# A change to a kernel

A Trainium2 kernel in Tile. Each change is traced through the code before it is run; then its result is given, and at the end why.

## The inputs

From the reference program:

~~~python
D_MODEL = 1024
BATCH = 1
SEQ = 2048
DEPTH = 2
DEC_BATCH = 1
DEC_SEQ = 64
PAST_LEN = 256
CHUNK = 64
HEAD_DIM = 64
N_HEADS_A = 16
N_KV_A = 2
WINDOW_A = 128
PAST_CHUNKS_A = WINDOW_A // CHUNK
N_HEADS_B = 16
PAST_CHUNKS_B = 8
REL_CLIP_B = 128
T5_BUCKETS = 32
T5_MAX_DIST = 128
WIDTH_A = N_HEADS_A * HEAD_DIM
WIDTH_B = N_HEADS_B * HEAD_DIM
IN_A = 2 * WIDTH_A + 2 * N_KV_A * HEAD_DIM
IN_B = 2 * WIDTH_B + 2 * N_HEADS_B * HEAD_DIM
EPS = 1e-6
NEG_INF = -1e30
kernel_name = 'hybrid_streaming_swa_sink_chunkband_step'
_drawn_inputs = setup_inputs
def setup_inputs(seed: int = 0) -> dict:
    key = jax.random.key(seed)
    ks = jax.random.split(key, 20)
    f32 = jnp.float32
    la = min(WINDOW_A, PAST_LEN)
    lb = min(PAST_CHUNKS_B * CHUNK, PAST_LEN)
    nrm = lambda k, shape, s=1.0: (jax.random.normal(k, shape, f32) * s).astype(f32)
    return {
        'x_prompt': nrm(ks[0], (BATCH, SEQ, D_MODEL)),
        'x_sample': nrm(ks[1], (DEC_BATCH, DEC_SEQ, D_MODEL)),
        'cache_k_a': nrm(ks[2], (DEC_BATCH, la, N_KV_A, HEAD_DIM)),
        'cache_v_a': nrm(ks[3], (DEC_BATCH, la, N_KV_A, HEAD_DIM)),
        'cache_k_b': nrm(ks[4], (DEC_BATCH, lb, N_HEADS_B, HEAD_DIM)),
        'cache_v_b': nrm(ks[5], (DEC_BATCH, lb, N_HEADS_B, HEAD_DIM)),
        't5_table': nrm(ks[6], (T5_BUCKETS, N_HEADS_A), 0.3),
        'norm_a': 1.0 + nrm(ks[7], (D_MODEL,), 0.02),
        'w_in_a': nrm(ks[8], (D_MODEL, IN_A), D_MODEL ** -0.5),
        'q_norm_a': 1.0 + nrm(ks[9], (HEAD_DIM,), 0.02),
        'k_norm_a': 1.0 + nrm(ks[10], (HEAD_DIM,), 0.02),
        'sinks_a': nrm(ks[11], (N_HEADS_A,), 0.5),
        'w_out_a': nrm(ks[12], (WIDTH_A, D_MODEL), WIDTH_A ** -0.5),
        'norm_b': 1.0 + nrm(ks[13], (D_MODEL,), 0.02),
        'w_in_b': nrm(ks[14], (D_MODEL, IN_B), D_MODEL ** -0.5),
        'q_norm_b': 1.0 + nrm(ks[15], (HEAD_DIM,), 0.02),
        'k_norm_b': 1.0 + nrm(ks[16], (HEAD_DIM,), 0.02),
        'rel_bias_b': nrm(ks[17], (N_HEADS_B, 2 * REL_CLIP_B + 1), 0.3),
        'w_out_b': nrm(ks[18], (WIDTH_B, D_MODEL), WIDTH_B ** -0.5),
    }
def setup_inputs(seed=0):
    import zlib
    import numpy as np
    out = dict(_drawn_inputs(seed))
    spreads = {}
    factors = {'t5_table': 2.804,
     'norm_a': 2.834,
     'q_norm_a': 8.0,
     'sinks_a': 64.0,
     'norm_b': 2.726,
     'q_norm_b': 8.0,
     'rel_bias_b': 4.377}
    for name, (base, spread) in spreads.items():
        noise = np.random.default_rng([zlib.crc32(name.encode()), seed]).standard_normal(out[name].shape)
        drawn = base * np.exp(spread * noise) if base else spread * noise
        out[name] = __import__('jax').numpy.asarray(drawn.astype(out[name].dtype))
    for name, factor in factors.items():
        out[name] = (out[name] * factor).astype(out[name].dtype)
    return out
~~~

## The kernel

This version passes the check below. Parts that the changes do not touch are left out, as marked.

~~~python
import math
from contextlib import ExitStack
import concourse.bass as bass
import concourse.tile as tile
from concourse import mybir
from concourse.masks import make_identity
from concourse._compat import with_exitstack
F32 = mybir.dt.float32
F32R = mybir.dt.float32r
AF = mybir.ActivationFunctionType
ALU = mybir.AluOpType
AX = mybir.AxisListType
P = 128
D = 1024
KC = 8
SEQ = 2048
TS = 64
TOK = SEQ + TS
UT = 256
NU = SEQ // UT
NT = SEQ // P
NO = 8
OT = TOK // NO
HD = 64
CA = 128
CB = 256
EPS = 1e-6
BIG = 1e30
VL = 383
WB = 3
XB = 3
XR = 5
XN = 7
EARLY = 3
MORE = 4.7
WN = 15
WP = 5
AVG_A = 5.02
AL, AP_ = 0.7, 4
BL, BP_ = 1.8, 4
FR = 0.6
KEEP = [1, 1] + [0] * (NU - 1)
PACE_B = 2.45
PACE_S = 2.9
QY = 1
QS = 0
NS = 4
DT = 256
ATTENTION = {
    "p", "ph", "pl", "q1", "G", "gt", "o1", "pa", "pb", "sq", "f", "nm", "sm", "VT", "VS",
}
AHEAD = 2
# ... lines 53 to 86 left out
):
    nc = tc.nc
    cp = ctx.enter_context(tc.tile_pool(name="cp", bufs=1))
    sb = ctx.enter_context(tc.tile_pool(name="sb", bufs=2))
    attention = ExitStack()
    at = attention.enter_context(tc.tile_pool(name="at", bufs=1, reuse_waits="tile"))
    pp = ctx.enter_context(tc.tile_pool(name="pp", bufs=2, space=bass.MemoryType.PSUM))
    dr = ctx.enter_context(tc.tile_pool(name="dr", bufs=1, space=bass.MemoryType.DRAM))
    uid = [0]
    def const(shape, name, dt=F32):
        return cp.tile(shape, dt, tag=name, name=name)
    def t(tag, shape, bufs=2, dt=F32):
        uid[0] += 1
        pool = at if tag in ATTENTION else sb
        return pool.tile(shape, dt, tag=tag, name=f"{tag}_{uid[0]}", bufs=bufs)
    def lasting(shape, name, dt=F32):
        return at.tile(shape, dt, tag=name, name=name, bufs=1)
    def psum(tag, cols, bufs, pool=None):
        uid[0] += 1
        return (pool or pp).tile([P, cols], F32, tag=tag, name=f"{tag}_{uid[0]}", bufs=bufs)
# ... lines 107 to 127 left out
    held = {}
    def constants():
        load(qkg, qk_gain)
        load(sink, sinks.partition_broadcast(P))
        load(tab[:32], t5_table)
        held["oh"] = oh = t("row", [P, VL], 2)
        load(oh[:32, :VL], t5_onehot)
        load(kgr, k_gain_row.partition_broadcast(P))
        nc.vector.tensor_scalar(qsc, qkg[:, 0:2], -1.0, 1.0, op0=ALU.mult, op1=ALU.mult)
        nc.vector.tensor_scalar(ksc, qkg[:, 2:4], HD ** 0.5, 1.0, op0=ALU.mult, op1=ALU.mult)
        nc.vector.tensor_scalar(nsink, sink, -1.0, 1.0, op0=ALU.mult, op1=ALU.mult)
        nc.vector.tensor_scalar(kgr, kgr, HD ** 0.5, 1.0, op0=ALU.mult, op1=ALU.mult)
    vec = dr.tile([2, 16, VL], F32, tag="vec", name="vec")
    skew = dr.tile([2, 16, P, VL], F32, tag="skew", name="skew")
    def behind(x, anchor):
        tc.add_manual_dep(
            x, anchor.name,
            mybir.DependencyInfo(mybir.DependencyClass.NoSync, mybir.DependencyReason.DATA),
            reason="order",
        )
    def bias_vectors_a():
        oh = held["oh"]
        ps = psum("tp", 512, 1)
        nc.tensor.matmul(ps[:16, :VL], tab[:32, :16], oh[:32, :VL], start=True, stop=True)
        held["va"] = va = t("row", [P, VL], 2)
        nc.vector.tensor_scalar(va[:16, :VL], ps[:16, :VL], -1.0, 1.0, op0=ALU.mult, op1=ALU.mult)
    def bias_vectors_b():
        held["vb"] = vb = t("res", [P, 2 * OT], 2)
        vr = t("res", [P, 2 * OT], 2)
        load(vr[:16, :257], rel_rev)
        nc.vector.memset(vb[:16, 0:127], 0.0)
        nc.vector.tensor_scalar(
            vb[:16, 127:383], vr[:16, 0:256], vr[:16, 0:1], -1.0, op0=ALU.subtract, op1=ALU.mult
        )
    def keep(layer):
        store(vec[layer], held[("va", "vb")[layer]][:16, :VL])
    def spread(layer, q):
        for h in range(4 * q, 4 * q + 4):
            row = t("row", [P, VL], 2)
            ld = load(row, vec[layer, h].partition_broadcast(P))
            st = store(skew[layer, h], row)
            if layer or q:
                behind(ld.ins, held["last"])
                behind(st.ins, held["last"])
    BT = lasting([P, 3 * 640], "BT")
# ... lines 173 to 202 left out
    def copy_caches(i):
        dst, src, n = (
            (ka_s, ck_a_rows[0], 64), (va_s, ck_a_rows[1], 64),
            (kb_s, ck_b_rows[0], 192), (vb_s, ck_b_rows[1], 192),
        )[i]
        behind(store(dst[0:n, :], src[64 : 64 + n, :]).ins, held["last"])
# ... lines 209 to 211 left out
    og = [dr.tile([P, KC, TOK], F32, tag=n, name=n) for n in ("oga", "ogb")]
    x1 = dr.tile([P, KC, TOK], F32, tag="x1", name="x1")
    xs = dr.tile([P, 2 * KC * TOK], F32, tag="xsa", name="xsa")
    xo = dr.tile([P, 4 * NU + 1, 8 * P], F32, tag="xo", name="xo")
    class Item:
        pass
    class Background:
        def __init__(self):
            self.queue, self.anchors, self.cost, self.lazy = [], {}, 0.0, False
        def put(self, cost, fn, urgent=False, lazy=False):
            it = Item()
            it.fn, it.cost, it.urgent = fn, cost, urgent
            if urgent:
                self.queue.insert(sum(q.urgent for q in self.queue), it)
            else:
                self.queue.append(it)
            self.cost += cost
            if not (self.lazy or lazy):
                self.run(it)
            return it
        def anchor(self, *instructions):
            for r in instructions:
                self.anchors[r.ins.engine] = r.ins
        def run(self, it):
            if it.fn is None:
                return
            fn, it.fn = it.fn, None
            self.queue.remove(it)
            self.cost -= it.cost
            traced = nc.cur_bb.bb.instructions
            start = len(traced)
            fn()
            for x in traced[start:]:
                a = self.anchors.get(x.engine)
                if a is not None and self.lazy:
                    tc.add_manual_dep(
                        x, a.name,
                        mybir.DependencyInfo(mybir.DependencyClass.NoSync, mybir.DependencyReason.DATA),
                        reason="background",
                    )
        def drain(self, budget):
            while self.queue and budget > 0:
                budget -= self.queue[0].cost
                self.run(self.queue[0])
        def share(self, least, parts):
            self.drain(max(least, self.cost / parts))
    bg = Background()
    def load_weights(g, *specs, small=-1):
        chunks, raws = [], []
        for src, C in specs:
            J = 512 // C
# ... lines 263 to 265 left out
        def fetch():
            c = len(raws)
            if c < len(chunks):
                src, C, J, _ = chunks[c]
                if spare and c % 2 and c > WB:
                    raw = t("p", [P, 640], 3)[:, :512]
                else:
                    raw = t("wraw", [P, 512], WB)
                rv = raw.rearrange("p (k c) -> p k c", k=J)
                held["w"] = load(rv, src).ins
                raws.append(rv)
        def split(i, w):
            def fn():
                _, C, J, k0 = chunks[i]
                rv = raws[i]
                if i == small:
                    w.h, w.l = ([t("ev", [P, 256], 4, F32R) for _ in range(2)] for _ in range(2))
                    for e in range(2):
                        split_to(w.h[e], w.l[e], rv[:, 0, 256 * e : 256 * e + 256])
                    fetch()
                    return
                w.h = wh = t("wh", [P, J, C], WN, F32R)
                w.l = wl = t("wl", [P, J, C], WN, F32R)
                if g is None:
                    nc.scalar.copy(wh, rv)
                    nc.vector.tensor_tensor(wl, rv, wh.bitcast(F32), op=ALU.subtract)
                else:
                    for j in range(J):
                        s = gain[:, g, k0 + j : k0 + j + 1]
                        r = nc.scalar.activation(wh[:, j, :], rv[:, j, :], AF.Identity, scale=s)
                        if C == 256:
                            held["wh"] = r.ins
                        nc.vector.scalar_tensor_tensor(
                            wl[:, j, :], rv[:, j, :], s, wh[:, j, :].bitcast(F32),
                            op0=ALU.mult, op1=ALU.subtract,
                        )
                fetch()
# ... lines 303 to 311 left out
        def emit(m=len(chunks)):
            while len(raws) < min(WB + spare, len(chunks)):
                fetch()
            for _ in range(min(m, len(todo))):
                i, w = todo.pop(0)
                w.item = bg.put(0.66, split(i, w), lazy=filler.n > 0)
        return ws, fetch, emit
    def weights_of(w, k):
        wt, j = w[k]
        bg.run(wt.item)
        return wt.h[:, j, :], wt.l[:, j, :]
    def weight_columns(w, k, c0, n):
        wt, j = w[k]
        bg.run(wt.item)
        if isinstance(wt.h, list):
            return tuple(a[c0 // 256][:, c0 % 256 : c0 % 256 + n] for a in (wt.h, wt.l))
        return tuple(a[:, j, c0 : c0 + n] for a in (wt.h, wt.l))
    def parts_of(xx, T, joint):
        if joint:
            return xx[:, : 4 * T].rearrange("p (k s) -> p k s", k=2), None
        v = xx[:, : 4 * T].rearrange("p (e k s) -> p e k s", e=2, k=2)
        return v[:, 0], v[:, 1]
    def load_act(src, o, T, squares=False, joint=False, lead=None, cache=None, cached=False):
# ... lines 335 to 337 left out
        def kept(c):
            return cache[:, o * 2 * KC + 4 * c * T : o * 2 * KC + 4 * (c + 1) * T]
        if cached:
            for c in range(4):
                xx = t("xx", [P, 4 * OT], XN, F32R)
                held["last"] = load(xx[:, : 4 * T].bitcast(F32), kept(c)).ins
                x.parts.append(parts_of(xx, T, joint))
            return x
        def fetch():
            c = len(raws)
            if c < 4:
                raw = t("xraw", [P, 2 * OT], XR)
                rv = raw[:, : 2 * T].rearrange("p (k s) -> p k s", k=2)
                held["last"] = load(rv, src[:, 2 * c : 2 * c + 2, o : o + T]).ins
                raws.append(rv)
        def split(c):
            def fn():
                if len(raws) <= c:
                    bg.run(x.squares[c - XB])
                rv = raws[c]
                xx = t("xx", [P, 4 * OT], XN, F32R)
                xh, xl = parts = parts_of(xx, T, joint)
                if joint:
                    nc.scalar.copy(xh[:, :, :T], rv)
                    nc.gpsimd.tensor_tensor(xh[:, :, T:], rv, xh[:, :, :T].bitcast(F32), op=ALU.subtract)
                else:
                    nc.scalar.copy(xh, rv)
                    nc.gpsimd.tensor_tensor(xl, rv, xh.bitcast(F32), op=ALU.subtract)
                x.parts.append(parts)
                if cache is not None:
                    store(kept(c), xx[:, : 4 * T].bitcast(F32))
                if not squares:
                    fetch()
            return fn
        def square(c):
            def fn():
                s2 = t("res", [P, 2 * OT], 2)[:, : 2 * T].rearrange("p (k s) -> p k s", k=2)
                sq = nc.scalar.activation(s2, raws[c], AF.Square)
                if lead is not None and c > 0:
                    behind(sq.ins, held["wh"])
                part = t("ev", [P, 256], 4)[:, : 2 * T if joint else T]
                nc.vector.tensor_tensor(part[:, :T], s2[:, 0], s2[:, 1], op=ALU.add)
                if x.sum:
                    nc.vector.tensor_tensor(x.sum[0][:, :T], x.sum[0][:, :T], part[:, :T], op=ALU.add)
                else:
                    x.sum.append(part)
                if joint and c == 3:
                    nc.vector.tensor_copy(x.sum[0][:, T:], x.sum[0][:, :T])
                fetch()
            return fn
        for _ in range(XB):
            fetch()
            if lead is not None:
                lead()
        for c in range(4):
            x.items.append(bg.put(0.52, split(c), lazy=lead is not None and c == 3))
            if squares:
                x.squares.append(bg.put(0.7, square(c), lazy=lead is not None and c > 0))
        return x
    rr = [const([P, NT + 1], f"rms{l}") for l in range(2)]
    kept = {}
    def sums_of(t0, n):
        u = t0 // UT
        if u not in kept:
            if u < 4:
                kept[u] = t("ev", [P, 256], 4)
            elif u < 6:
                kept[u] = t("row", [P, VL], 2)
            else:
                kept[u] = BT[:, 512 + UT * (u - 6) :]
        return kept[u][:, t0 % UT : t0 % UT + n]
    def add_squares(half, m, o, rv):
        s2 = [t("pa", [P, 384], 4)[:, :OT] for _ in range(2)]
        for k in range(2):
            nc.scalar.activation(s2[k], rv[:, k], AF.Square)
        def fn():
            if half or m == 3:
                nc.vector.tensor_tensor(s2[0], s2[0], s2[1], op=ALU.add)
            cut = (o // UT + 1) * UT
            for t0, t1 in ((o, cut), (cut, o + OT)):
                a, b = (s2[k][:, t0 - o : t1 - o] for k in range(2))
                acc = sums_of(t0, t1 - t0)
                if half or m == 3:
                    b = acc
                nc.vector.tensor_tensor(acc, a, b, op=ALU.add)
                if half == 1 and m == 3 and t0 == SEQ:
                    nc.vector.tensor_copy(sums_of(TOK, TS), sums_of(SEQ, TS))
        return fn
    def scales_of(t0, t1):
        ps = psum("o", 512, 1)
        w = t1 - t0
        for i in range(w):
            tok = (t0 + i) * P
            nc.tensor.matmul(ps[:, 2 * i : 2 * i + 2], sums_of(tok, P), ones, start=True, stop=True)
        v = t("f", [P, 16], 3)[:, :w]
        nc.vector.tensor_scalar(
            v, ps[:, : 2 * w].rearrange("p (i e) -> p i e", e=2)[:, :, 0], 1.0 / D, EPS, op0=ALU.mult, op1=ALU.add
        )
        nc.gpsimd.tensor_tensor(rr[1][:, t0:t1], v, mhalf[:, :w], op=ALU.pow)
    def token_scales(layer, unit, x, ps):
# ... lines 438 to 441 left out
        _, T, tiles = unit
        for i, (tt, t0, n) in enumerate(tiles):
            nc.tensor.matmul(ps[:, 2 * i : 2 * i + 2], part[:, i * P : (i + 1) * P], ones, start=True, stop=True)
        v = t("ms", [P, 4])
        w = len(tiles)
# ... lines 447 to 457 left out
        _, T, tiles = unit
# ... lines 459 to 477 left out
    def project_b(e, n, xc, w, res):
        ps = psum("pj", 512, 2)
        for k in range(KC):
            wh, wl = weights_of(w, k)
            if n < P:
                xk = xc.joint[:, k]
                if k == 0:
                    nc.tensor.matmul(ps, xk, wh, start=True, stop=False)
                nc.tensor.matmul(ps[:n], xk[:, :n], wl, start=False, stop=False)
                if k > 0:
# ... lines 488 to 499 left out
    SLOT = {n: i for i, n in enumerate(("A11", "A12", "A21", "A22"))}
    def operand(xx):
        v = xx[:, : 8 * P].rearrange("p (e k s) -> p e k s", e=2, k=4)
        return v[:, 0], v[:, 1]
    def load_b(unit, hp):
        u, T, tiles = unit
        x = Item()
        x.op, x.items = {}, []
        def cached(n, i):
            xx = t("xx", [P, 4 * OT], XN, F32R)
            held["last"] = load(xx[:, : 8 * P].bitcast(F32), xo[:, i]).ins
            return xx
        def split(xx, xh, xl, rv, i):
            nc.scalar.copy(xh, rv)
            nc.gpsimd.tensor_tensor(xl, rv, xh.bitcast(F32), op=ALU.subtract)
            store(xo[:, i], xx[:, : 8 * P].bitcast(F32))
        if T == TS:
# ... lines 517 to 519 left out
            raw = t("xraw", [P, 2 * OT], XR)[:, :512].rearrange("p (k s) -> p k s", k=8)
            held["last"] = load(raw, x1[:, :, SEQ:TOK]).ins
            def fn():
                xx = t("xx", [P, 4 * OT], XN, F32R)
                x.joint = v = xx[:, : 8 * P].rearrange("p (k s) -> p k s", k=8)
                split(xx, v[:, :, :TS], v[:, :, TS:], raw, 4 * NU)
            x.items.append(bg.put(0.52, fn))
            return x
        names = ("A11", "A12", "A21", "A22")
        raw = {}
        def raws():
            for e in range(2):
                for i in range(2):
                    r = t("xraw", [P, 2 * OT], XR)[:, :512].rearrange("p (k s) -> p k s", k=4)
                    held["last"] = load(r, x1[:, 4 * i : 4 * i + 4, u * UT + e * P : u * UT + e * P + P]).ins
                    raw["A%d%d" % (e + 1, i + 1)] = r
        def part(n, src):
            def fn():
                xx = t("xx", [P, 4 * OT], XN, F32R)
                xh, xl = operand(xx)
                split(xx, xh, xl, raw[src], 4 * u + SLOT[n])
                x.op[n] = xh, xl
            return fn
        if hp == 0:
            raws()
            x.items = [bg.put(0.52, part(n, n)) for n in names]
        else:
            for n in names:
                x.op[n] = operand(cached(n, 4 * u + SLOT[n]))
        return x
    def project(tile_, xc, w, C, res, ps=None):
        tt, t0, n = tile_
        ps = ps or psum("pj", 512, 2)
        for k in range(KC):
            wh, wl = weights_of(w, k)
            xh, xl = xc.parts[k // 2]
            if xl is None:
                if k == 0:
                    nc.tensor.matmul(ps[:, :C], xh[:, k % 2, :], wh, start=True, stop=False)
                nc.tensor.matmul(ps[:n, :C], xh[:, k % 2, :n], wl, start=False, stop=False)
                if k > 0:
# ... lines 561 to 592 left out
    def head_norm(n, src, whole=False):
        H = src.shape[1] // HD
        f = []
        def squares_whole():
            sq = t("sq", [P, 256], 2)
            f.append(t("f", [P, 16], 3)[:, :4])
            fv = f[0][:n, :H]
            nc.scalar.activation(sq[:n, : H * HD], src, AF.Square)
            nc.vector.tensor_reduce(fv, sq[:n, : H * HD].rearrange("p (h d) -> p h d", d=HD), axis=AX.X, op=ALU.add)
            nc.vector.tensor_scalar(fv, fv, HD * EPS, 1.0, op0=ALU.add, op1=ALU.mult)
            nc.gpsimd.tensor_tensor(fv, fv, mhalf[:n, :H], op=ALU.pow)
        def squares():
            sq = t("sq", [P, 256], 2)
            f.append(t("f", [P, 16], 3)[:, :4])
            fv = f[0][:n, :H]
            for h in range(H):
                c = slice(h * HD, (h + 1) * HD)
                nc.vector.tensor_tensor_reduce(
                    out=sq[:n, c], in0=src[:, c], in1=src[:, c], op0=ALU.mult, op1=ALU.add,
                    scale=1.0, scalar=HD * EPS, accum_out=fv[:, h : h + 1],
                )
            nc.gpsimd.tensor_tensor(fv, fv, mhalf[:n, :H], op=ALU.pow)
        def scale():
            fv = f[0][:n, :H]
            sv = src.rearrange("p (h d) -> p h d", d=HD)
            nc.vector.tensor_tensor(sv, sv, fv.unsqueeze(2).to_broadcast([n, H, HD]), op=ALU.mult)
        return [bg.put(0.15 * H, squares_whole if whole else squares, True), bg.put(0.1 * H, scale, True)]
    def gate(n, g):
        def fn():
            W = g.shape[1]
            e = t("sq", [P, 256], 2)
            nc.scalar.activation(e[:n, :W], g, AF.Tanh, scale=0.5)
            nc.vector.scalar_tensor_tensor(g, e[:n, :W], 1.0, g, op0=ALU.add, op1=ALU.mult)
        return [bg.put(0.3, fn)]
    def split_v(n, src, vt):
        sv = src.rearrange("p (h d) -> p h d", d=HD)
        nc.scalar.copy(vt[:n, :, 0:HD], sv)
        nc.gpsimd.tensor_tensor(vt[:n, :, HD:P], sv, vt[:n, :, 0:HD].bitcast(F32), op=ALU.subtract)
    def store_kv(layer, n, kn, v, kdst, vdst):
        def fn():
            ko = t("sq", [P, 256], 2)[:, : 2 * HD]
            nc.gpsimd.tensor_tensor(ko[:n], kn, kgr[:n, layer, :], op=ALU.mult)
            store(kdst, ko[:n])
            store(vdst, v)
        return bg.put(0.1, fn)
    KA = lasting([P, SEQ], "KA", F32R)
    KB = lasting([P, SEQ], "KB", F32R)
    VT = t("VT", [P, NT, 2, P], 1, F32R)
    KSA = lasting([P, CB + TS], "KSA", F32R)
    KSB = lasting([P, CB + TS], "KSB", F32R)
    VS = t("VS", [P, 3, 2, P], 1, F32R)
    def value_tiles():
        if "VB" not in held:
            held["VB"] = t("VT", [P, NT, 2 * HD], 1), t("VS", [P, 3, 2 * HD], 1)
        return held["VB"]
    def split_to(dst_hi, dst_lo, src, scale=None):
        if scale is None:
            a = nc.scalar.copy(dst_hi, src)
            b = nc.vector.tensor_tensor(dst_lo, src, dst_hi.bitcast(F32), op=ALU.subtract)
        else:
            a = nc.scalar.activation(dst_hi, src, AF.Identity, scale=scale)
            b = nc.vector.scalar_tensor_tensor(
                dst_lo, src, scale, dst_hi.bitcast(F32), op0=ALU.mult, op1=ALU.subtract
            )
        return a, b
# ... lines 658 to 676 left out
    def transpose(out, in_):
        n = in_.shape[0]
        nc.tensor.transpose(out, in_, ident[:n, :n])
# ... lines 680 to 682 left out
    def zero(x):
        nc.gpsimd.memset(x.bitcast(F32), 0.0)
    for q in Q2:
        zero(q[64:128])
    def low_queries():
        turn[0] += 1
        return Q2[turn[0] % 2]
    class Filler:
        def __init__(self):
            self.jobs, self.n, self.gen, self.done, self.total = [], -1, None, 0.0, 0.0
            self.attending = False
        def add(self, prefetch, weights, gen, early=True):
            j = Item()
            j.prefetch, j.weights, j.gen, j.early = prefetch, weights, gen, early
            self.jobs.append(j)
        def step(self):
# ... lines 699 to 722 left out
            if not self.attending:
                bg.drain(FR * c)
            return True
        def to(self, mark):
            while self.done < mark - 0.01 and self.step():
                pass
    filler = Filler()
    finished = {}
    def layer_a():
# ... lines 732 to 734 left out
        def add_unit(qd, place, unit):
# ... lines 736 to 742 left out
            def prefetch():
                lead = None
                if qd == 0 and u == 0:
                    (st.wkv, st.w[0]), lead, st.emit[0] = load_weights(0, (w_kv_a, 256), (w_qg_a[0], 512))
                cache = None if qd < KEEP[u] else xs
                sums = qd == 0 and u < 2
                if qd == 0 and u > 1:
                    row_scales(unit)
                st.x[qd, u] = x = load_act(x0, u * UT, T, sums, T == TS, lead, cache, qd > KEEP[u])
                if qd == 0 and u == 0:
                    constants()
                return x
            def weights(*m):
                if qd not in st.emit:
                    (st.w[qd],), _, st.emit[qd] = load_weights(0, (w_qg_a[qd], 512))
                st.emit[qd](*m)
                if qd == 0:
                    for q in st.x[0, 0].squares:
                        bg.run(q)
            def take_kv(it, ps):
                tt, t0, n = it.tile
                last = u == NU
                it.kv = pr = evacuate(0, tt, n, ps, 256, 0)
                kn, v = pr[:n, 0:128], pr[:n, 128:256]
                split_v(n, v, VS[:, 1] if last else VT[:, tt])
                it.knorm = head_norm(n, kn)
                if last:
                    it.knorm.append(store_kv(0, n, kn, v, ka_s[64:128, :], va_s[64:128, :]))
                elif tt == NT - 1:
                    it.knorm.append(store_kv(0, n, kn, v, ka_p, va_p))
            def take_qg(it, ps):
                tt, t0, n = it.tile
                it.pr, it.gate = evacuate(0, tt, n, ps, 512, 256)
                it.todo += head_norm(n, it.pr[:n, 0:256]) + gate(n, it.gate[:n])
                it.ready = True
            def both(gens):
                left, c = list(gens), [0.0] * len(gens)
                while left:
                    for g in list(left):
                        try:
                            yield next(g)
                        except StopIteration as e:
                            c[left.index(g)] = e.value
                            left.remove(g)
                return c
# ... lines 788 to 882 left out
        def queries(it, tp):
            n = it.tile[2]
            it.q1 = q1 = t("q1", [P, 4, P], 2, F32R)
            it.q2 = q2 = low_queries().rearrange("p (h s) -> p h s", h=4)
            d1 = [q1.rearrange("p (j e) s -> p j e s", e=2)[:, :, hh, :n] for hh in range(2)]
            d2 = [q2.rearrange("p (j e) s -> p j e s", e=2)[0:64, :, hh, :n] for hh in range(2)]
            src = [tp[r].rearrange("p (j s) -> p j s", j=2) for r in halves]
            for hh, rows in enumerate(halves):
                nc.scalar.activation(d1[hh][rows], src[hh], AF.Identity, scale=qsc[rows, 0:1])
            it.todo = []
            it.low = d1, d2, src
        def lows(it):
            d1, d2, src = it.low
            for hh, rows in enumerate(halves):
                nc.vector.scalar_tensor_tensor(
                    d2[hh], src[hh], qsc[rows, 0:1], d1[hh][rows].bitcast(F32),
                    op0=ALU.mult, op1=ALU.subtract,
                )
            for hh, rows in enumerate(halves):
                nc.vector.tensor_copy(d1[hh][halves[1 - hh]], d1[hh][rows].bitcast(F32))
        def scores(it):
# ... lines 904 to 914 left out
            K = (KA, KB)[kv]
            if u == NU:
                K = (KSA, KSB)[kv]
# ... lines 918 to 927 left out
            for h in range(4):
                if h % 2 == 0:
                    S = psum_a("sa", 512, 4)
                    Sv += [S[:, 0:256], S[:, 256:512]]
                nc.tensor.matmul(Sv[h][:n, :nk], it.q1[:, h, :n], keys_, start=True, stop=False)
                nc.tensor.matmul(Sv[h][:n, :nk], it.q2[:, h, :n], keys_, start=False, stop=True)
            it.nm = nm = t("nm", [P, 4], 3)
            it.sm = sm = t("sm", [P, 4], 3)
# ... lines 936 to 961 left out
        def values(it):
# ... lines 963 to 967 left out
            for c, (vt, kn) in enumerate(it.vts):
                PT = psum_a("sa", 512, 4)
# ... lines 970 to 975 left out
        def outputs(it):
# ... lines 977 to 979 left out
            O = psum("o", 512, 1)
# ... lines 981 to 992 left out
        def pipeline():
            N = len(items)
# ... lines 995 to 1018 left out
    def gate_t(GT, n):
        J = GT.shape[1]
        gt = t("gt", [P, 256], 1)
        gtv = gt[:, : J * n].rearrange("p (j s) -> p j s", j=J)
        nc.scalar.activation(gtv, GT, AF.Identity, scale=0.5)
        return gtv
    def finish_pairs(Ov, gtv, n, dst):
        J = gtv.shape[1]
        o1 = t("o1", [P, 256])
        o1v = o1[:, : J * n].rearrange("p (j s) -> p j s", j=J)
        for hh, rows in enumerate(halves):
            nc.scalar.copy(o1v[rows], Ov[64:128, :, hh, :])
        for hh, rows in enumerate(halves):
            nc.vector.tensor_tensor(o1v[rows], Ov[0:64, :, hh, :], o1v[rows], op=ALU.add)
        nc.gpsimd.tensor_tensor(o1v, gtv, o1v, op=ALU.mult)
        store(dst, o1v)
    def layer_b():
# ... lines 1036 to 1038 left out
        def add_unit(hp, unit):
# ... lines 1040 to 1042 left out
            its.append(it)
            last = u == NU
            cols = slice(2 * hp * HD, (2 * hp + 2) * HD)
            def prefetch():
                for j in range(NO):
                    assert finished["x1", j] == 2 or j * OT >= u * UT + T
                st.x[hp, u] = x = load_b(unit, hp)
                return x
            def weights(*m):
                if hp not in st.emit:
                    (st.w[hp],), _, st.emit[hp] = load_weights(1, (w_in_b[hp], 512))
                st.emit[hp](*m)
            def take_qk(e, pr):
                n = tiles[e][2]
                it.prs[e] = pr
                it.todo += head_norm(n, pr[:n, 0:256], True)
            def take_vg(e, v, g):
                tt, _, n = tiles[e]
                vb, vs = value_tiles()
                nc.gpsimd.tensor_copy(vs[:n, 2] if last else vb[:n, tt], v[:n])
                it.gate[e] = g
                it.todo += gate(n, g[:n])
            def keep_kv(e, v):
                tt, _, n = tiles[e]
                kn = it.prs[e][:n, 128:256]
                if last:
                    it.todo.append(store_kv(1, n, kn, v[:n], kb_s[192:256, cols], vb_s[192:256, cols]))
                elif tt >= NT - 4:
                    o = (tt - (NT - 4)) * P
                    it.todo.append(store_kv(1, n, kn, v[:n], kb_p[o : o + P, cols], vb_p[o : o + P, cols]))
# ... lines 1073 to 1095 left out
        def queries(it):
# ... lines 1097 to 1100 left out
            if u == 1:
                load_cache(ckt_b[it.hp], cv_b[it.hp], CB, True)
            tp = psum("tp", 512, 1)
            for e, (tt, t0, n) in enumerate(tiles):
# ... lines 1105 to 1118 left out
            def low(hh, rows):
                def fn():
                    nc.vector.scalar_tensor_tensor(
                        q2[rows, hh, :T], qt[hh], qsc[rows, 1:2], q1[rows, hh, :T].bitcast(F32),
                        op0=ALU.mult, op1=ALU.subtract,
                    )
                    nc.vector.scalar_tensor_tensor(
                        kd[hh][halves[1 - hh]], kt[hh], gk[rows], kd[hh][rows].bitcast(F32),
                        op0=ALU.mult, op1=ALU.subtract,
                    )
                    nc.vector.tensor_copy(q1[halves[1 - hh], hh, :T], q1[rows, hh, :T].bitcast(F32))
                return fn
            it.todo = [bg.put(1.0, low(hh, rows), True) for hh, rows in enumerate(halves)]
        def scores(it, i, h):
            u, T, tiles = it.unit
# ... lines 1134 to 1136 left out
            bias = st.bias[hp][h]
            last = u == NU
            tt, t0, n = tiles[i]
            if i == 0 and h == 0:
# ... lines 1141 to 1144 left out
                it.p, it.pt = {}, {}
                it.base = 0 if last else max(tt - 4, 0)
            if last:
                K, k0, nk = (KSA, KSB)[h], 0, CB + TS
                near, b0 = P, 256
# ... lines 1150 to 1153 left out
            S = psum_b("sb", 1024, 2)
            rows = halves[h]
            o = 512 - near
            for c0, c1 in ((0, near), (near, nk)):
# ... lines 1158 to 1160 left out
                dst = S[:n, o + c0 : o + c1]
                nc.tensor.matmul(dst, it.q1[:, h, t0 : t0 + n], kk, start=True, stop=False)
                nc.tensor.matmul(dst, it.q2[:, h, t0 : t0 + n], kk, start=False, stop=True)
            nmh = it.nm[:n, 2 * i + h : 2 * i + h + 1]
            it.p[i, h] = p = t("p", [P, 640], 3)
            if last:
                nc.gpsimd.memset(p[:n, nk : 3 * P], 0.0)
                nc.gpsimd.memset(p[n:, : 3 * P], 0.0)
# ... lines 1169 to 1177 left out
            if i == len(tiles) - 1 and h == 1:
                w = 2 * len(tiles)
                nc.vector.reciprocal(it.sm[:n, :w], it.sm[:n, :w])
                it.G = G = t("G", [P, 256])
                if last:
                    nc.gpsimd.memset(G[n:, :P], 0.0)
                for e in range(len(tiles)):
# ... lines 1185 to 1190 left out
        def values(it, i, h):
            u, T, tiles = it.unit
            last = u == NU
            tt, t0, n = tiles[i]
            if i == 0:
                it.pt[h] = t(("ph", "pl")[h], [P, 6, 256], 2)
            if last:
                sizes, kb = [P, P, P], 0
            else:
                kt0 = max(tt - 4, 0)
                sizes, kb = [P] * (tt - kt0 + 1), kt0 - it.base
            PT = psum_b("sb", 1024, 2)
# ... lines 1203 to 1209 left out
        def gates(it):
            u, T, tiles = it.unit
            it.O = psum("o", 512, 1)
            GT = it.O[:, UT:]
            for e, (_, t0, _) in enumerate(tiles):
                transpose(GT[:, t0 : t0 + P], it.G[:, e * P : (e + 1) * P])
            it.gt = gate_t(GT[:, :T].rearrange("p (j s) -> p j s", j=1), T)
        def outputs(it):
            u, T, tiles = it.unit
            last = u == NU
            sizes = it.sizes
            O, gt = it.O, it.gt
            vb, vs = value_tiles()
            if last:
                mm = [(vs[:, c], c, 0, TS) for c in range(len(sizes))]
            else:
# ... lines 1226 to 1244 left out
        def pipeline():
            filler.attending = False
            bg.lazy = True
            zero(value_tiles()[1][TS:, 2])
            for q in Q2:
# ... lines 1250 to 1252 left out
            filler.to(its[1].mark)
            filler.attending = True
            prev = pend = None
            for x, it in enumerate(its):
                heads = [(i, h) for h in range(2) for i in range(len(it.unit[2]))]
                c0 = filler.done
                end, near = c0 + (PACE_B if len(heads) == 4 else PACE_S) * len(heads), 1e9
                if x + 2 < len(its):
                    near = its[x + 2].mark
# ... lines 1262 to 1264 left out
                def goal(s):
                    filler.to(c0 + min((end - c0) * s / (2 * len(heads)), (near - c0) * s / NS))
                for y, (i, h) in enumerate(heads):
# ... lines 1268 to 1283 left out
                    if y == (QY if len(heads) == 4 else QS) and x + 1 < len(its):
                        queries(its[x + 1])
                        near = 1e9
                assert x + 2 >= len(its) or its[x + 2].ready
            values(*prev)
# ... lines 1289 to 1294 left out
        return pipeline
    def output_jobs(layer, half, xin, xout, W, count, early=True, small=-1):
        st = Item()
        st.x, st.emit = {}, None
        def weights(*m):
            if st.emit is None:
                (st.w,), _, st.emit = load_weights(None, ((w_o_a, w_o_b)[layer][half], 512), small=small)
            st.emit(*m)
        def add_unit(j):
            o = j * W
            def prefetch():
                for u, T, tiles in units:
                    if u * UT < o + W and u * UT + T > o:
                        assert finished[layer, u] == (4 * len(tiles), 8)[layer]
                st.x[j] = x = load_act(og[layer], o, W)
                return x
# ... lines 1311 to 1346 left out
    def sample_output(st, xx):
# ... lines 1348 to 1353 left out
        nc.gpsimd.tensor_tensor(x[:, :, TS:], raw, x[:, :, :TS].bitcast(F32), op=ALU.subtract)
        def work(half):
            ps = psum("pj", 512, 2)
            rt = psum(("tp", "o")[half], 512, 1)
            for k in (0, 7, 1, 2, 3, 4, 5, 6):
                wide = 256 if isinstance(st[half].w[k][0].h, list) else 512
                for c in range(0, 512, wide):
                    wh, wl = weight_columns(st[half].w, k, c, wide)
                    out = ps[:, c : c + wide]
                    if k == 0:
                        nc.tensor.matmul(out, x[:, k], wh, start=True, stop=False)
                    nc.tensor.matmul(out[:TS], x[:, k, :TS], wl, start=False, stop=False, skip_group_check=wide < 512)
                    if k > 0:
                        nc.tensor.matmul(out, x[:, k], wh, start=False, stop=k == 6, skip_group_check=wide < 512)
            for m in range(4):
                transpose(rt[:TS, m * P : (m + 1) * P], res[:, 4 * half + m])
            a = t("res", [P, 2 * OT], 2)[:, :512]
            nc.scalar.copy(a, ps)
            nc.vector.tensor_tensor(a[:TS], ps[:TS], a[TS:], op=ALU.add)
            nc.vector.tensor_tensor(a[:TS], rt[:TS], a[:TS], op=ALU.add)
            store(y_s[:, 512 * half : 512 * half + 512], a[:TS])
        return work
    def block_output(ow, pw, st):
        LAST = (SEQ - 2 * DT) // (2 * DT)
        s = Item()
        s.A, s.R, s.x, s.T, s.q = {}, {}, {}, {}, {}
        def ot(tag, shape, bufs, dt=F32):
            uid[0] += 1
            return ow.tile(shape, dt, tag=tag, name=f"{tag}_{uid[0]}", bufs=bufs)
        def banks(name):
            if name == "b":
                return [psum("pj", 512, 2) for _ in range(2)]
            if name == "d":
                return [psum("tp", 512, 1), psum("o", 512, 1)]
            return [psum("pw", 512, 4, pw) for _ in range(2)]
        def weight_raw(k):
            q = {}
            for pair in (((1, 1), (0, 1)), ((0, 0), (1, 0))):
                r = ot("R", [P, 1024], 6)
                for e, (i, n) in enumerate(pair):
                    q[i, n] = v = r[:, 512 * e : 512 * e + 512]
                    kk = 4 * i + k
                    load(v, w_o_b[n, kk // 2, :, kk % 2, :])
            s.q[k] = q
        def weight_sums(k):
            q = s.q[k]
            t3, t2, t1, t4 = q[0, 1], q[0, 0], q[1, 1], q[1, 0]
            op = nc.vector.tensor_tensor
            op(t3, q[1, 1], t3, op=ALU.subtract)
            op(t2, t2, t3, op=ALU.add)
            if k % 2 == 0:
                s.t4 = ot("p1", [P, 1024], 2)
            keep4 = s.t4[:, 512 * (k % 2) : 512 * (k % 2) + 512]
            op(keep4, t4, t2, op=ALU.subtract)
            op(t1, t1, t2, op=ALU.subtract)
            for n, v in (("t2", t2), ("t3", t3), ("t1", t1)):
                w = ot("tw", [P, 2, 512], 12, F32R)
                nc.scalar.copy(w[:, 0], v)
                e = nc.vector if n == "t2" else nc.gpsimd
                e.tensor_tensor(w[:, 1], v, w[:, 0].bitcast(F32), op=ALU.subtract)
                s.T[n, k] = w[:, 0], w[:, 1]
            s.last = keep4
        def weight_last(k, v):
            def fn():
                w = t("wh", [P, 1, 512], WN, F32R)[:, 0], t("wl", [P, 1, 512], WN, F32R)[:, 0]
                nc.scalar.copy(w[0], v)
                nc.gpsimd.tensor_tensor(w[1], v, w[0].bitcast(F32), op=ALU.subtract)
                s.T["t4", k] = w
            return fn
        def columns(n, k, m):
            if n[0] == "t":
                return tuple(a[:, m * P : m * P + P] for a in s.T[n, k])
            i, j = int(n[1]), int(n[2])
            return weight_columns(st[j].w, 4 * i + k, m * P, P)
        def pair(x):
            return x.rearrange("p (k s) -> p k s", k=2)
        def raw(b, i, j):
            if b >= LAST:
                return
            o = 2 * DT * (b + 1) + i * DT
            out = []
            for c in range(2):
                if (i, j) == (0, 1) or (i, j, c) == (1, 1, 1):
                    r = ot("oq", [P, 512], 3)
                else:
                    r = t("xraw", [P, 2 * OT], XR)[:, :512]
                k = 4 * j + 2 * c
                load(pair(r), og[1][:, k : k + 2, o : o + DT])
                out.append(r)
            s.A[b, i, j] = out
        def residual(b, i, j):
            if b >= LAST:
                return
            o = 2 * DT * (b + 1) + i * DT
            s.R[b, i, j] = r = ot("R", [P, 1024], 6)
            load(r.rearrange("p (k s) -> p k s", k=4), x1[:, 4 * j : 4 * j + 4, o : o + DT])
        def operand(g):
# ... lines 1451 to 1453 left out
            A = lambda i, j: s.A[b, i, j]
            op = nc.vector.tensor_tensor
            if n == 2:
                s.A[b, "s1"] = [ot("os", [P, 512], 4) for _ in range(2)]
                s.A[b, "s2"] = [ot("os", [P, 512], 4) for _ in range(2)]
            out = []
            for c in range(2):
                if n == 2:
                    s1, s2 = s.A[b, "s1"][c], s.A[b, "s2"][c]
                    op(s1, A(1, 0)[c], A(1, 1)[c], op=ALU.add)
                    op(s2, s1, A(0, 0)[c], op=ALU.subtract)
                    op(A(0, 1)[c], A(0, 1)[c], s2, op=ALU.subtract)
                elif n == 4:
                    op(A(1, 0)[c], A(0, 0)[c], A(1, 0)[c], op=ALU.subtract)
                key = ((b, 0, 0), (b, 0, 1), (b, 0, 1), (b, "s2"), (b, 1, 0), (b, "s1"), (b, 1, 1))[n]
                a = s.A[key][c]
                xx = t("xx", [P, 4 * OT], XN, F32R)
                hi, lo = xx[:, :512], xx[:, 512:1024]
                nc.scalar.copy(hi, a)
                e = nc.vector if c else nc.gpsimd
                e.tensor_tensor(lo, a, hi.bitcast(F32), op=ALU.subtract)
                out.append((pair(hi), pair(lo)))
            s.x[g] = out
        def product(b, n):
            g = 7 * b + n
            if n == 3:
                raw(b + 1, 0, 0)
                raw(b + 1, 0, 1)
                residual(b + 1, 0, 0)
            elif n == 4:
                raw(b + 1, 1, 0)
                raw(b + 1, 1, 1)
                residual(b + 1, 0, 1)
            elif n == 6:
                residual(b + 1, 1, 1)
                residual(b + 1, 1, 0)
            operand(g + AHEAD)
            x = s.x.pop(g)
            name = "aacbbdb"[n]
            first = n in (0, 2, 3, 5)
            if first:
                s.bank[name] = banks(name)
            acc = s.bank[name]
            w = ("w00", "w10", "w11", "t2", "t3", "t1", "t4")[n]
            dsts = (
                (), ((0, 0),), ((0, 1),), ((0, 1),), ((1, 1),), ((1, 1), (0, 1)), ((1, 0),)
            )[n]
            R = lambda i, j: s.R[b, i, j]
            def add(e, i, j, srcs):
                r = R(i, j)
                e.tensor_tensor(r[:, 512 * h : 512 * h + 512], srcs, r[:, 512 * h : 512 * h + 512], op=ALU.add)
            if n == 0:
                s.p1 = ot("p1", [P, 1024], 2)
            for h in range(2):
                for e in range(2):
                    m = 2 * h + e
                    dst = acc[h][:, DT * e : DT * e + DT]
                    for k in range(4):
                        xh, xl = (a[:, k % 2] for a in x[k // 2])
                        wh, wl = columns(w, k, m)
                        nc.tensor.matmul(dst, wh, xh, start=first and e == 0 and k == 0, stop=False, skip_group_check=True)
                        nc.tensor.matmul(dst, wh, xl, start=False, stop=False, skip_group_check=True)
                        nc.tensor.matmul(dst, wl, xh, start=False, stop=k == 3, skip_group_check=True)
                if n == 0:
                    nc.scalar.copy(s.p1[:, 512 * h : 512 * h + 512], acc[h])
                else:
                    for i, j in dsts:
                        add(nc.vector, i, j, acc[h])
            if 1 <= n <= 3:
                for h in range(2):
                    add(nc.gpsimd, *((1, 1), (0, 1), (1, 0))[n - 1], s.p1[:, 512 * h : 512 * h + 512])
            for i, j in dsts if n in (1, 5, 6) else ():
                o = 2 * DT * (b + 1) + i * DT
                store(y[:, 4 * j : 4 * j + 4, o : o + DT], R(i, j).rearrange("p (k s) -> p k s", k=4))
        s.bank = {}
        def run(sample):
            left = filler.total - filler.done
            for k in range(3):
                weight_raw(k)
            work = sample(ot("sx", [P, 1024], 1, F32R))
            for k in range(4):
                if k == 1:
                    weight_raw(3)
                weight_sums(k)
                bg.put(0.7, weight_last(k, s.last), lazy=True)
                if k == 1:
                    filler.to(filler.done + left / 2)
                    for i, j in ((0, 0), (0, 1), (1, 0), (1, 1)):
                        raw(0, i, j)
                    operand(0)
                    operand(1)
            for i, j in ((0, 1), (1, 1), (1, 0), (0, 0)):
                residual(0, i, j)
            filler.to(filler.total)
            work(1)
            work(0)
            bg.drain(1e9)
            for b in range(LAST):
                for n in range(7):
                    product(b, n)
        return run
    with tc.manual_schedule(engines={mybir.EngineType.PE}):
        attend_a = layer_a()
        for half in range(2):
            output_jobs(0, half, x0, x1, OT, NO)
        attend_b = layer_b()
        st = {1: output_jobs(1, 1, x1, y, DT, 2)}
        st[0] = output_jobs(1, 0, x1, y, DT, 2, False, 7)
        with tc.tile_pool(name="pa", bufs=4, space=bass.MemoryType.PSUM) as scores_pool[0]:
            attend_a()
        with tc.tile_pool(name="pb", bufs=2, space=bass.MemoryType.PSUM) as scores_pool[0]:
            attend_b()
        filler.attending = False
        attention.close()
        with tc.tile_pool(name="ow", bufs=1, reuse_waits="tile") as ow, tc.tile_pool(
            name="pw", bufs=4, space=bass.MemoryType.PSUM, reuse_waits="tile"
        ) as pw:
            block_output(ow, pw, st)(lambda xx: sample_output(st, xx))
_OUTS = [
    (P, KC, SEQ),
    (TS, D),
    (P, 2 * HD),
    (P, 2 * HD),
    (512, D),
    (512, D),
    (P, 2 * HD),
    (P, 2 * HD),
    (CB, D),
    (CB, D),
]
def _t5_onehot():
    import numpy as np
    rel = np.arange(VL) - 255
    n = np.abs(rel)
    lim = [12, 16, 23, 32, 46, 64, 91]
    large = 8 + np.sum(n[:, None] >= np.array(lim)[None, :], axis=1)
    b = np.where(rel > 0, 16, 0) + np.where(n < 8, n, large)
    oh = np.zeros((32, VL), np.float32)
    oh[b, np.arange(VL)] = 1.0
    return oh
def kernel(**inputs):
    import numpy as np
    import concourse.bacc as _bacc
    import concourse.tile as _tile
    from concourse import mybir as _mybir
    from concourse.bass_utils import run_bass_kernel_spmd as _run
    a = {k: np.asarray(v) for k, v in inputs.items()}
    def kblocks(w):
        n = w.shape[1]
        return w.reshape(4, 2, P, n).transpose(0, 2, 1, 3)
# ... lines 1604 to 1658 left out
    for name, arr in ins.items():
        arr = np.ascontiguousarray(arr)
        arrays[f"in_{name}_dram"] = arr
        args.append(
            nc.dram_tensor(f"in_{name}_dram", arr.shape, _mybir.dt.from_np(arr.dtype), kind="ExternalInput").ap()
        )
    for i, shape in enumerate(_OUTS):
        args.append(nc.dram_tensor(f"out_{i}_dram", shape, _mybir.dt.float32, kind="ExternalOutput").ap())
    with _tile.TileContext(nc, schedule_with_timeline_sim=True) as tc:
        hybrid_encoder_kernel(tc, *args)
    r = _run(nc, [arrays], core_ids=[0])
# ... lines 1670 to 1675 left out
~~~

## The check

Each version is built for the chip and then run in the instruction-level simulator with its race detector on. The run must end, and the outputs must be finite and agree with the reference within bounds. A version can fail by a data race, a semaphore race, a deadlock, NaN or inf, wrong values, a read of memory that it has not written, or a refusal by the build. The simulator fills memory that was never written with NaN and refuses most reads of bytes that still belong to an earlier tile. Tile gives a tile its slot at its first write; tiles of one tag take their slots in the order in which the code first writes them, while other ready work may be reordered; a deadlock over slots is found when the kernel is built.

## Change 1, to the kernel above

~~~diff
--- before.py
+++ after.py
@@ -1545,11 +1545,12 @@
             for i, j in ((0, 1), (1, 1), (1, 0), (0, 0)):
                 residual(0, i, j)
             filler.to(filler.total)
-            work(1)
-            work(0)
-            bg.drain(1e9)
             for b in range(LAST):
                 for n in range(7):
+                    if (b, n) == (0, 2):
+                        work(1)
+                        work(0)
+                        bg.drain(1e9)
                     product(b, n)
         return run
     with tc.manual_schedule(engines={mybir.EngineType.PE}):
~~~

### Trace

1. The diff has one hunk.
   - It removes `work(1)`, `work(0)` and `bg.drain(1e9)` from before the product loop.
   - It puts them back inside the loop, just before `product(0, 2)`, so `product(0, 0)` and `product(0, 1)` are now traced first.
   - PSUM tags touched: `pj`, `tp`, `o` (work) and `pw` (products).
   - SBUF tags touched include `sx`, `res`, `ev`, `xx`, `os`, `p1`, `wh`, `wl`. No shape or index changes.

2. Does the block run exactly once? `(b, n)` equals `(0, 2)` only for b=0, n=2. LAST = (2048-512)//512 = 3, so the loop reaches it, and b=1 and b=2 skip it. Nothing is lost or repeated.

3. Do the PSUM banks clash? `name = "aacbbdb"[n]` gives "a" for n=0 and n=1, which is two `pw` banks out of 4. n=2 takes "c", the other two. `pj` is first taken at n=3, and `tp` and `o` at n=5. `work` takes one `pj` tile and one of `tp`/`o` per half. The pools have 2+1+1+4 = 8 banks together, and the open group "a" shares none with `work`. This closes.

4. Are the operands of the first two products written? `operand(0)` and `operand(1)` run at k == 1, and `product(0, 0)` adds `operand(2)`. The weights "w00" and "w10" are `st[0].w[0..7]`, and `weight_columns` calls `bg.run(wt.item)` before reading. "t4" is first read at n=6, and its items are drained at (0,2). No name is read before it exists. Parts of `operand` are left out.

5. Which tiles hold `p1`, with 2 slots? In `weight_sums`, `if k % 2 == 0: s.t4 = ot("p1", [P, 1024], 2)` makes tile 1 (k=0,1) and tile 2 (k=2,3). Each half is `keep4`, whose last reader is `weight_last(k, s.last)`: an ACT copy `nc.scalar.copy(w[0], v)` and a GpSimd subtract. In `product(0, 0)`, `s.p1 = ot("p1", [P, 1024], 2)` is the third tile. Its first write, `nc.scalar.copy(s.p1[:, ...], acc[h])`, needs tile 1 or tile 2 released. So at least two `weight_last` jobs must finish first.

6. Can `weight_last` finish that early? It writes new `wh` and `wl` tiles, with WN = 15.
   - The output weights have C=512, so J = 512//512 = 1: 8 chunks for `st[1]` and 8 for `st[0]`.
   - Chunk 7 of `st[0]` is `small=7` and goes to `ev`. That leaves 8+7 = 15 tiles, and every slot is full.
   - `st[0].w[0..6]` and `st[1].w[4..7]` are still needed by later products through "w00", "w10" and "w11".
   - Only `st[1].w[0..3]` can free four slots, and their last reader is `work(1)`: `weight_columns(st[half].w, k, c, wide)` with k = 0..3.

7. Might the filler drain `weight_last` earlier and avoid this? `bg.drain(FR * c)` could trace it before `work`. Tracing it earlier does not free a slot, since the 16th `wh` tile still waits for a release that includes the matmuls of `work(1)`. Both possibilities give the same dependence. Parts of `step` are left out, but they do not decide this.

8. Does PE need the `s.p1` copy before reaching `work(1)`? The body is under `tc.manual_schedule(engines={mybir.EngineType.PE})`, so PE keeps the traced order: product 0, product 1, then `work(1)`. Product 1 has `first` false and reuses `acc = s.bank["a"]`. Its matmuls write `acc[0]` and `acc[1]`, which the ACT copies of product 0 read. Those writes must wait for the copies, both because the partial sum p1 has to be saved first and because the accesses share a bank. The Trainium skill's PSUM page also says that an ACT read against a TensorE write on one bank and quadrant must be kept apart.

9. The chain closes on itself. Matmuls of `product(0, 1)` wait for the `s.p1` copy. The copy waits for a `p1` slot, which waits for `weight_last(0)` and `weight_last(1)` (or 2 and 3). Those wait for `wh`/`wl` slots, which wait for `work(1)`, and `work(1)` stands behind `product(0, 1)` on PE. Reordering on ACT or GpSimd cannot break it, because every link is a data, slot or PE-order dependence.

10. As a counter-check, the earlier order puts `work(1)` on PE first. It frees four `wh` slots, then four `weight_last` jobs free both `p1` tiles, then product 0 copies. The counts fit exactly: 15 = 16-1, with four tiles freed for four.

11. Remaining places: `xx` demand from `operand(2)` and `operand(3)` is released product by product. The tags of `res` and of the raw tile in `sample_output` are left out, and the verdict does not rest on them. The slot cycle holds on any schedule, so the forecast is that the build finds a deadlock while giving out slots, before any value is computed.

Verdict before the run: it deadlocks (chance of passing: 3 in 100).

### Result

The version deadlocked.

~~~text
DeadlockException: Deadlock detected!
Tile wh_5296_25705 (needed by I-25707, InstTensorCopy from kernel.py::1419) is waiting for a slot of tag 'wh' of pool 'sb' (bufs=15); all of that tag's slots are held by wh_5033_24405, wh_5039_24429, wh_5042_24435, wh_5045_24441, wh_5050_24461, wh_5116_24745, wh_5120_24763, wh_5122_24767, wh_5210_25257, wh_5218_25303, wh_5221_25309, wh_5224_25315, wh_5231_25344, wh_5234_25350, wh_5236_25354.
Tile p1_5339_25906 (needed by I-25931, InstTensorCopy from kernel.py::1518) is waiting for a slot of tag 'p1' of pool 'ow' (bufs=2); all of that tag's slots are held by p1_5285_25668, p1_5313_25792.
Tile R_5372_26332 (needed by I-26333, InstDMACopy from kernel.py::1449) is waiting for a slot of tag 'R' of pool 'ow' (bufs=6); all of that tag's slots are held by R_5320_25817, R_5321_25819, R_5322_25821, R_5323_25823, R_5356_26142, R_5365_26212.
Tile xx_5349_26077 (needed by I-26078, InstTensorCopy from kernel.py::1472) is waiting for a slot of tag 'xx' of pool 'sb' (bufs=7); all of that tag's slots are held by xx_5311_25784, xx_5312_25787, xx_5335_25895, xx_5336_25901, xx_5340_25957, xx_5341_25960, xx_5348_26073.
Tile oq_5364_26210 (needed by I-26211, InstDMACopy from kernel.py::1441) is waiting for a slot of tag 'oq' of pool 'ow' (bufs=3); all of that tag's slots are held by oq_5308_25776, oq_5354_26138, oq_5355_26140.
Tile xraw_5362_26206 (needed by I-26207, InstDMACopy from kernel.py::1441) is waiting for a slot of tag 'xraw' of pool 'sb' (bufs=5); all of that tag's slots are held by xraw_5306_25772, xraw_5307_25774, xraw_5352_26134, xraw_5353_26136, xraw_5361_26204.
If the tiles on a line above must be live at the same time, raise bufs= for their tag or give some of them another tag.
  line 1668, in kernel: with _tile.TileContext(nc, schedule_with_timeline_sim=True) as tc:
~~~

## Trying a fix

Steps 5 to 9 found it: `p1_5339_25906` lacks a slot behind the t4 tiles `p1_5285_25668` and `p1_5313_25792`; `wh_5296_25705` lacks one of 15 until `work(1)`, behind `product(0, 1)`. `s.p1` needs storage independent of t4: two `wraw` tiles, idle once every weight is split.

~~~diff
--- before.py
+++ after.py
@@ -1504,5 +1504,5 @@
                 e.tensor_tensor(r[:, 512 * h : 512 * h + 512], srcs, r[:, 512 * h : 512 * h + 512], op=ALU.add)
             if n == 0:
-                s.p1 = ot("p1", [P, 1024], 2)
+                s.p1 = [t("wraw", [P, 512], WB) for _ in range(2)]
             for h in range(2):
                 for e in range(2):
@@ -1516,5 +1516,5 @@
                         nc.tensor.matmul(dst, wl, xh, start=False, stop=k == 3, skip_group_check=True)
                 if n == 0:
-                    nc.scalar.copy(s.p1[:, 512 * h : 512 * h + 512], acc[h])
+                    nc.scalar.copy(s.p1[h], acc[h])
                 else:
                     for i, j in dsts:
@@ -1522,5 +1522,5 @@
             if 1 <= n <= 3:
                 for h in range(2):
-                    add(nc.gpsimd, *((1, 1), (0, 1), (1, 0))[n - 1], s.p1[:, 512 * h : 512 * h + 512])
+                    add(nc.gpsimd, *((1, 1), (0, 1), (1, 0))[n - 1], s.p1[h])
             for i, j in dsts if n in (1, 5, 6) else ():
                 o = 2 * DT * (b + 1) + i * DT
~~~

The product 0 copies no longer wait for `weight_last`, so PE can pass product 1 and reach `work(1)`, which frees four `wh` and `wl` slots. Both halves fit the three `wraw` slots, and no pool grows. In later blocks the second half waits only for product 3's additions in the preceding block. The remaining risk is a left-out line of `sample_output` that holds `wraw` until `work`; one such tile would still leave two slots. Chance of passing: 87 in 100.

The patched version passed the check.

The check's pass confirms that freeing `s.p1` from the `p1` slots removes the deadlock; the patched version was not run on a chip. The patch cures the fault and keeps products 0 and 1 ahead of `work(1)`. It gives up room: three half-size `wraw` slots hold one and a half `s.p1` values, so the next block's second half may wait for GpSimd additions. The printed code shows no other place to mend.

## Why change 1 failed

The deciding rule comes from the code's PE order and the message's slot waits: a tile's first write must not wait for a slot whose release stands, in PE order, behind an instruction that itself waits for that write. Before the change, `work(1)` was traced ahead of `product(0, 0)`, which protected the same `p1` and `wh` lines. The other waits, on `R`, `xx`, `oq` and `xraw`, are likely consequences of the stalled products.

On a chip. The build stops while the instructions are being ordered, so no program exists and nothing reaches a chip.

The trace in hindsight. The forecast of a deadlock was right. Step 9 decided it, built on the counts of steps 5 and 6 and the PE order of step 8; the message lists as many holders as those steps counted.

Step 7 left open, on the partly unprinted `step`, when `weight_last` is traced. The number in `wh_5296_25705` lies between those of the two `p1` holders, so at least one job was traced before the products, as that step allowed. The cycle is the same either way.

Step 11 rested nothing on its left-out lines. The trace named no second fault, and the run of the patched version showed none.

To carry over. When work on an engine with fixed order is moved later, list the tiles whose last reader moves with it. Then follow each full tag's waiting writer, through any further full tag, to see whether instructions now standing ahead of that work need it.
